# A change to a kernel

A Trainium2 kernel in Tile for eight cores. Each change is traced through the code before it is run; then its result is given, and at the end why.

## The inputs

From the reference program:

~~~python
D_MODEL = 1024
BATCH = 1
SEQ = 256
DEPTH = 1
DEC_BATCH = 1
DEC_SEQ = 1024
PAST_LEN = 128
N_META = 16
GRID_W = 64
HEAD_DIM = 64
ATTN_WIDTH = D_MODEL // 2
N_Q_HEADS = ATTN_WIDTH // HEAD_DIM
N_KV_HEADS = N_Q_HEADS // 4
Q_PER_KV = N_Q_HEADS // N_KV_HEADS
KV_WIDTH = N_KV_HEADS * HEAD_DIM
FOURIER_WIDTH = D_MODEL // 2
N_FOURIER_GROUPS = 4
FOURIER_GROUP = FOURIER_WIDTH // N_FOURIER_GROUPS
D_FF = -(-(8 * D_MODEL) // (3 * 256)) * 256
IN_WIDTH = ATTN_WIDTH + 2 * KV_WIDTH + FOURIER_WIDTH + 2 * D_MODEL
ROPE_AXIS_DIM = HEAD_DIM // 2
ROPE_THETA = 10000.0
Q_BLOCK = 128
EPS = 1e-6
kernel_name = "hybrid_fnet_gqa_axial_rope_encoder"
_drawn_inputs = setup_float32
def setup_float32(seed: int = 0) -> dict:
    key = jax.random.key(0)
    ks = jax.random.split(key, 14)
    def w(k, shape, fan_in, extra=1.0):
        return jax.random.normal(k, shape, jnp.float32) * (fan_in ** -0.5) * extra
    def gain(k, shape):
        return 1.0 + 0.02 * jax.random.normal(k, shape, jnp.float32)
    return {
        "x_prompt": jax.random.normal(ks[0], (BATCH, SEQ, D_MODEL), jnp.float32),
        "x_sample": jax.random.normal(ks[1], (DEC_BATCH, DEC_SEQ, D_MODEL), jnp.float32),
        "meta_tokens": jax.random.normal(ks[2], (N_META, D_MODEL), jnp.float32),
        "norm_mix_g": gain(ks[3], (DEPTH, D_MODEL)),
        "w_in": w(ks[4], (DEPTH, D_MODEL, IN_WIDTH), D_MODEL),
        "q_norm_g": gain(ks[5], (DEPTH, HEAD_DIM)),
        "k_norm_g": gain(ks[6], (DEPTH, HEAD_DIM)),
        "w_attn_o": w(ks[7], (DEPTH, ATTN_WIDTH, D_MODEL), ATTN_WIDTH),
        "w_four_o": w(ks[8], (DEPTH, FOURIER_WIDTH, D_MODEL), FOURIER_WIDTH),
        "w_out": w(ks[9], (DEPTH, D_MODEL, D_MODEL), D_MODEL),
        "norm_ffn_g": gain(ks[10], (DEPTH, D_MODEL)),
        "w_ffn_in": w(ks[11], (DEPTH, D_MODEL, 2 * D_FF), D_MODEL),
        "w_ffn_out": w(ks[12], (DEPTH, D_FF, D_MODEL), D_FF),
        "final_norm_g": gain(ks[13], (D_MODEL,)),
    }
def setup_float32(seed=0):
    import zlib
    import numpy as np
    out = dict(_drawn_inputs(seed))
    spreads = {}
    factors = {'norm_mix_g': 6.827,
     'q_norm_g': 8.0,
     'k_norm_g': 8.0,
     'norm_ffn_g': 4.168,
     'final_norm_g': 2.739}
    for name, (base, spread) in spreads.items():
        noise = np.random.default_rng([zlib.crc32(name.encode()), seed]).standard_normal(out[name].shape)
        drawn = base * np.exp(spread * noise) if base else spread * noise
        out[name] = __import__('jax').numpy.asarray(drawn.astype(out[name].dtype))
    for name, factor in factors.items():
        out[name] = (out[name] * factor).astype(out[name].dtype)
    return out
def setup_inputs():
    return {k: jnp.asarray(v).astype(jnp.bfloat16) for k, v in setup_float32(0).items()}
~~~

## The kernel

This version passes the check below. Lines that stand in the diff are not repeated here, as marked.

~~~python
import numpy as np
# ... lines 2 to 7 stand in the diff
F32 = mybir.dt.float32
ACT = mybir.ActivationFunctionType
ALU = mybir.AluOpType
AX = mybir.AxisListType
NT = 160
# ... lines 13 to 19 stand in the diff
    ones = np.ones((128, 128))
    blk = np.kron(np.eye(2), np.ones((64, 64)))
    cb = np.concatenate([ident, ones, blk], 1).astype(bf)
    d = np.arange(128)
    perm = np.zeros((128, 128))
    perm[d, np.where(d % 32 < 16, d + 16, d - 16)] = 1.0
    a2 = 2 * np.pi * (np.outer(d, d) % 128) / 128
    cf = np.concatenate([perm, np.cos(a2) / np.sqrt(128), -np.sin(a2) / np.sqrt(128)], 1).astype(np.float16)
    inv = 1.0 / (10000.0 ** (np.arange(0, 32, 2) / 32.0))
    rope = np.zeros((8, 128, 2, NX))
    css = np.zeros((8, 128, 8, 256))
    csm = np.zeros((8, 16, 320))
    csp = np.zeros((8, 128, 2, 64))
    for r in range(8):
        ts = 128 * r + np.arange(128)
        tp = 32 * r + np.arange(32)
        row = np.concatenate([ts // 64, tp // 64, np.full(16, -1)]).astype(np.float64)
        col = np.concatenate([ts % 64, tp % 64, np.arange(16)]).astype(np.float64)
        dd = d % 64
        fr = inv[dd % 16]
        ang = np.where((dd < 32)[:, None], fr[:, None] * row[None], fr[:, None] * col[None])
        rope[r, :, 0] = np.cos(ang)
        rope[r, :, 1] = np.sin(ang) * np.where(dd % 32 < 16, -1.0, 1.0)[:, None]
        l = 16 + ts
        n = np.arange(1040)
        an = 2 * np.pi * (np.outer(n, l) % 1040) / 1040
        cs = np.concatenate([np.cos(an), np.sin(an)], 1) / np.sqrt(1040)
        css[r] = cs[16:].reshape(8, 128, 256).transpose(1, 0, 2)
        csm[r, :, :256] = cs[:16]
        l = 16 + tp
        n = np.arange(272)
        an = 2 * np.pi * (np.outer(n, l) % 272) / 272
        cs = np.concatenate([np.cos(an), np.sin(an)], 1) / np.sqrt(272)
# ... lines 53 to 58 stand in the diff
    nc = tc.nc
    cb_n, cf_n, rope_n, css_n, csm_n, csp_n = _consts()
    cb_d = nc.inline_tensor(cb_n, name="c_cb")
    cf_d = nc.inline_tensor(cf_n, name="c_cf")
    rope_d = nc.inline_tensor(rope_n, name="c_rope")
    css_d = nc.inline_tensor(css_n, name="c_css")
    csm_d = nc.inline_tensor(csm_n, name="c_csm")
    csp_d = nc.inline_tensor(csp_n, name="c_csp")
    pid = nc.sync.partition_id()
    from contextlib import ExitStack
    with ExitStack() as es:
        cp = es.enter_context(tc.tile_pool(name="cp", bufs=1))
        wk = es.enter_context(tc.tile_pool(name="wk", bufs=2))
        pp = es.enter_context(tc.tile_pool(name="pp", bufs=1, space=bass.MemoryType.PSUM))
# ... lines 73 to 80 stand in the diff
        cb = cp.tile([128, 3, 128], BF, name="cb")
        nc.sync.dma_start(out=cb[:], in_=cb_d[:, :].rearrange("p (a b) -> p a b", a=3))
        cf = cp.tile([128, 3, 128], F16, name="cf")
        nc.scalar.dma_start(out=cf[:], in_=cf_d[:, :].rearrange("p (a b) -> p a b", a=3))
        gal = cp.tile([32, 128], BF, name="gal")
        nc.vector.memset(gal[:], 0.0)
        for i, nm in enumerate(("norm_mix_g", "norm_ffn_g", "final_norm_g")):
            a = ins[nm][0] if nm != "final_norm_g" else ins[nm]
            nc.scalar.dma_start(out=gal[8 * i:8 * i + 8], in_=a.rearrange("(k p) -> k p", p=128))
        for i, nm in enumerate(("q_norm_g", "k_norm_g")):
            for h in range(2):
                nc.scalar.dma_start(out=gal[24 + i:25 + i, 64 * h:64 * h + 64], in_=ins[nm][:, :])
        ident = cb[:, 0, :]
        ones = cb[:, 1, :]
# ... lines 95 to 114 stand in the diff
            for k in range(4):
                kk = hf * 4 + k
                nc.tensor.transpose(pt[:, k, 0:128], xs[:, kk * 128:(kk + 1) * 128], ident)
                nc.tensor.transpose(pt[:, k, 128:176], xp[:, kk * 128:(kk + 1) * 128], ident[0:48, 0:48])
            nc.vector.tensor_copy(out=xT[:, hf * 4:hf * 4 + 4, :], in_=pt[:])
            nc.scalar.activation(sq[:, hf * 4:hf * 4 + 4, :], pt[:], ACT.Square)
        ptg = pA([128, 32], BF, name="ptg")
        nc.tensor.transpose(ptg[:], gal[:], ident[0:32, 0:32])
        g = cp.tile([128, 32], F32, name="g")
        nc.vector.tensor_copy(out=g[:], in_=ptg[:])
        gb = cp.tile([128, 2], F16, name="gb")
        nc.vector.tensor_copy(out=gb[:], in_=ptg[:, 24:26])
        pgp = pA([128, 2], F32, name="pgp")
        nc.tensor.matmul(pgp[:], lhsT=perm, rhs=gb[:], start=True, stop=True)
        gpm = cp.tile([128, 2], F32, name="gpm")
        nc.vector.tensor_copy(out=gpm[:], in_=pgp[:])
        def rstd_of(sq_t, n, width, name):
            ps = pA([128, width], F32, name="ss" + name)
            for k in range(n):
                nc.tensor.matmul(ps[:], lhsT=ones, rhs=sq_t[:, k, :], start=(k == 0), stop=(k == n - 1))
            ln = wk.tile([128, width], F32, name="ln" + name, bufs=1)
            nc.scalar.activation(ln[:], ps[:], ACT.Ln, bias=eps[:], scale=1.0 / 1024)
            r = cp.tile([128, width], F32, name="r" + name)
            nc.scalar.activation(r[:], ln[:], ACT.Exp, scale=-0.5)
            return r
        r1 = rstd_of(sq, 8, NX, "1")
        hT = cp.tile([128, 8, NX], F16, name="hT", tag="hT")
        for k in range(8):
            nc.vector.scalar_tensor_tensor(out=hT[:, k, :], in0=xT[:, k, :], scalar=g[:, k:k + 1], in1=r1[:], op0=ALU.mult, op1=ALU.mult)
        def rope_block(src, nb, width, gi, out):
            sqk = wk.tile([128, nb, width], BF, name="sqk%d" % nb, bufs=1)
            nc.scalar.activation(sqk[:], src, ACT.Square)
            ps = pA([128, nb, width], F32, name="psn")
            nc.tensor.matmul(ps[:], lhsT=blk, rhs=sqk[:], start=True, stop=True)
            ln = wk.tile([128, nb, width], F32, name="lnk%d" % nb, bufs=1)
            nc.scalar.activation(ln[:], ps[:], ACT.Ln, bias=eps[:], scale=1.0 / 64)
            rs = wk.tile([128, nb, width], F32, name="rsk%d" % nb, bufs=1)
            nc.scalar.activation(rs[:], ln[:], ACT.Exp, scale=-0.5)
            qn = wk.tile([128, nb, width], F16, name="qn%d" % nb, bufs=1)
            nc.vector.tensor_tensor(out=qn[:], in0=src, in1=rs[:], op=ALU.mult)
            pr = pA([128, nb, width], F32, name="psr")
            nc.tensor.matmul(pr[:], lhsT=perm, rhs=qn[:], start=True, stop=True)
            t1 = wk.tile([128, nb, width], F32, name="t1%d" % nb, bufs=1)
            t2 = wk.tile([128, nb, width], F32, name="t2%d" % nb, bufs=1)
            for b in range(nb):
                nc.vector.scalar_tensor_tensor(out=t1[:, b, :], in0=qn[:, b, :], scalar=g[:, 24 + gi:25 + gi], in1=rope[:, 0, 0:width], op0=ALU.mult, op1=ALU.mult)
                nc.vector.scalar_tensor_tensor(out=t2[:, b, :], in0=pr[:, b, :], scalar=gpm[:, gi:gi + 1], in1=rope[:, 1, 0:width], op0=ALU.mult, op1=ALU.mult)
            nc.vector.tensor_tensor(out=out, in0=t1[:], in1=t2[:], op=ALU.add)
# ... lines 163 to 209 stand in the diff
        w_ao = w_aof[:, 0]
        w_fo = w_aof[:, 1]
        for h in range(2):
            nc.sync.dma_start(out=w_aof[64 * h:64 * h + 64, 0], in_=ins["w_attn_o"][0, 256 * h:256 * h + 256, :].rearrange("(b d) f -> d b f", d=64))
# ... lines 214 to 238 stand in the diff
        for kv in range(2):
            lo = 64 * kv
            sm = pA([128, 4, 16], F32, name="sm")
            for b in range(4):
                nc.tensor.matmul(sm[:, b, :], lhsT=qT[lo:lo + 64, b, 0:128], rhs=kT[lo:lo + 64, 160:176], start=True, stop=True)
            nc.vector.reduce_max(mm_[:, 4 * kv:4 * kv + 4], sm[:], axis=AX.X)
# ... lines 245 to 251 stand in the diff
                S = pp.tile([128, 1024], F32, name="S", tag="S", bufs=2)
                for c in range(2):
                    nc.tensor.matmul(S[:, c * 512:c * 512 + 512], lhsT=qT[lo:lo + 64, b, 0:128], rhs=kA[lo:lo + 64, c * 4:c * 4 + 4, 0:128], start=True, stop=True)
                m1 = wk.tile([128, 1], F32, name="m1")
                nc.vector.reduce_max(m1[:], S[:], axis=AX.X)
                nm = wk.tile([128, 1], F32, name="nm")
                nc.vector.tensor_scalar(out=nm[:], in0=m1[:], scalar1=mm_[:, h:h + 1], scalar2=-0.125, op0=ALU.max, op1=ALU.mult)
                P = wk.tile([128, 1024], BF, name="P")
                s1_ = wk.tile([128, 1], F32, name="s1_")
                s2_ = wk.tile([128, 1], F32, name="s2_")
                nc.scalar.activation(P[:], S[:], ACT.Exp, bias=nm[:], scale=0.125, accum_out=s1_[:])
                nc.scalar.activation(PM[:, b, :], smS[:, h, :], ACT.Exp, bias=nm[:], scale=0.125, accum_out=s2_[:])
                rc = wk.tile([128, 1], F32, name="rc")
# ... lines 265 to 271 stand in the diff
                for c in range(8):
                    nc.tensor.transpose(T[:, c, :], P2[:, c * 128:c * 128 + 128], ident)
                nc.vector.tensor_copy(out=PT[:, 0:4, b, :], in_=T[:, 0:4, :])
                nc.scalar.copy(out=PT[:, 4:8, b, :], in_=T[:, 4:8, :])
            pm = pA([16, 4, 128], BF, name="pm")
            for b in range(4):
                nc.tensor.transpose(pm[:, b, :], PM[:, b, :], ident)
            PTm = wk.tile([16, 4, 128], BF, name="PTm")
# ... lines 280 to 286 stand in the diff
            lo = 64 * kv
            S = pA([128, 272], F32, name="Sp")
            nc.tensor.matmul(S[:, 0:256], lhsT=qP[lo:lo + 64].rearrange("p b q -> p (b q)"), rhs=kA[lo:lo + 64, :, 128:160], start=True, stop=True)
            nc.tensor.matmul(S[:, 256:272], lhsT=qP[lo:lo + 64].rearrange("p b q -> p (b q)"), rhs=kT[lo:lo + 64, 160:176], start=True, stop=True)
            m1 = wk.tile([128, 1], F32, name="m1")
            nc.vector.reduce_max(m1[:], S[:], axis=AX.X)
            nm = wk.tile([128, 1], F32, name="nm")
            nc.vector.tensor_scalar(out=nm[:], in0=m1[:], scalar1=-0.125, scalar2=None, op0=ALU.mult)
            P = wk.tile([128, 272], BF, name="Pp")
            s1_ = wk.tile([128, 1], F32, name="s1_")
            nc.scalar.activation(P[:], S[:], ACT.Exp, bias=nm[:], scale=0.125, accum_out=s1_[:])
            rr = wk.tile([128, 1], F32, name="rr")
            nc.vector.reciprocal(out=rr[:], in_=s1_[:])
            P2 = wk.tile([128, 272], BF, name="P2p")
            nc.vector.tensor_scalar(out=P2[:], in0=P[:], scalar1=rr[:], scalar2=None, op0=ALU.mult)
            T = pA([128, 3, 128], BF, name="Tp")
            nc.tensor.transpose(T[:, 0, :], P2[:, 0:128], ident)
            nc.tensor.transpose(T[:, 1, :], P2[:, 128:256], ident)
            nc.tensor.transpose(T[0:16, 2, :], P2[:, 256:272], ident)
            PTp = wk.tile([128, 3, 128], BF, name="PTp")
            nc.vector.tensor_copy(out=PTp[:, 0:2], in_=T[:, 0:2])
# ... lines 308 to 326 stand in the diff
            nc.tensor.matmul(py[:, 0:128], lhsT=cf[:, 1, :], rhs=ab[:, 0:128], start=True, stop=False)
            nc.tensor.matmul(py[:, 0:128], lhsT=cf[:, 2, :], rhs=ab[:, 128:256], start=False, stop=True)
# ... lines 329 to 335 stand in the diff
            for m in range(mn):
                cs = slice((m0 + m) * 128, (m0 + m) * 128 + 128)
                for k in range(4):
                    nc.tensor.matmul(pa[:, m, :], lhsT=w_ao[:, k, cs], rhs=oT[:, k, :], start=(k == 0), stop=(k == 3))
                for k in range(4):
                    nc.tensor.matmul(pb[:, m, :], lhsT=w_fo[:, k, cs], rhs=yT[:, k, :], start=(k == 0), stop=(k == 3))
            t1 = wk.tile([128, 3, NT], BF, name="g1")
            t2 = wk.tile([128, 3, NT], BF, name="g2")
            nc.vector.scalar_tensor_tensor(out=t1[:, 0:mn], in0=tg[:, m0:m0 + mn, :], scalar=1.0, in1=pa[:, 0:mn], op0=ALU.add, op1=ALU.mult)
            nc.vector.scalar_tensor_tensor(out=t2[:, 0:mn], in0=tg[:, 8 + m0:8 + m0 + mn, :], scalar=1.0, in1=pb[:, 0:mn], op0=ALU.add, op1=ALU.mult)
            nc.vector.tensor_tensor(out=mg[:, m0:m0 + mn, :], in0=t1[:, 0:mn], in1=t2[:, 0:mn], op=ALU.add)
        x2 = cp.tile([128, 8, NT], F32, name="x2")
        sq2 = cp.tile([128, 8, NT], BF, name="sq2", tag="sq")
        for (m0, mn) in chunks(8, 3):
            px = pA([128, 3, NT], F32, name="px")
            for m in range(mn):
                cs = slice((m0 + m) * 128, (m0 + m) * 128 + 128)
                for k in range(8):
# ... lines 354 to 404 stand in the diff
            s0, s1 = cc.sems
            i0 = cc.remote_dma_broadcast_einops(oA[:], os_[:], remote_sem=s0, repeat="R p f -> S p R f")
            i1 = cc.remote_dma_broadcast_einops(oP[:], op_[:], remote_sem=s1, repeat="R p f -> S p R f")
            cc.wait_inc(s0, i0, acquire=[oA[:]])
            cc.wait_inc(s1, i1, acquire=[oP[:]])
        nc.sync.dma_start(out=outs[1][0].rearrange("(r p) f -> p r f", p=128), in_=oA[:])
        nc.scalar.dma_start(out=outs[0][0].rearrange("(r p) f -> p r f", p=32), in_=oP[:])
~~~

## The check

Each version is built for the chip and then run in the instruction-level simulator with its race detector on. The run must end, and the outputs must be finite and agree with the reference within bounds. A version can fail by a data race, a semaphore race, a deadlock, NaN or inf, wrong values, a read of memory that it has not written, or a refusal by the build. The simulator fills memory that was never written with NaN and refuses most reads of bytes that still belong to an earlier tile. Tile gives a tile its slot at its first write; tiles of one tag take their slots in the order in which the code first writes them, while other ready work may be reordered; a deadlock over slots is found when the kernel is built.

## Change 1, to the kernel above

~~~diff
--- before.py
+++ after.py
@@ -2,6 +2,7 @@
 import ml_dtypes
 from concourse import mybir
 import concourse.bass as bass
+from concourse.libnrt import PhysicalAddress, get_dma_mask_from_physical, logical_to_physical_core_id
 A8 = ("core_a", "core_b", "hbm")
 BF = mybir.dt.bfloat16
 F16 = mybir.dt.float16
@@ -13,7 +14,7 @@
 NX = 176
 GROUPS = [list(range(8))]
 def input_shard_spec():
-    return {"x_sample": (None, A8, None), "x_prompt": (None, A8, None)}
+    return {"x_sample": (None, A8, None), "x_prompt": (None, A8, None), "w_ffn_out": (None, "hbm", None)}
 def _consts():
     bf = ml_dtypes.bfloat16
     ident = np.eye(128)
@@ -53,6 +54,11 @@
         csp[r] = cs[16:].reshape(2, 128, 64).transpose(1, 0, 2)
         csm[r, :, 256:] = cs[:16]
     return cb, cf, rope.astype(np.float16), css.astype(np.float16), csm.astype(np.float16), csp.astype(np.float16)
+def peer(arm, rank):
+    lg = arm.logical - arm.logical % 8 + rank
+    phys = logical_to_physical_core_id(lg, arm.node_id_4 & 1, trn_type="TRN2")
+    pa = PhysicalAddress.from_phys(phys)
+    return dict(pid=pa.pnc, routing_id=pa.rid, dma_engine_mask=get_dma_mask_from_physical(arm.pa.phys, phys))
 def chunks(n, c):
     return [(i, min(c, n - i)) for i in range(0, n, c)]
 def kernel(tc, ins, outs):
@@ -73,8 +79,8 @@
         wp = es.enter_context(tc.tile_pool(name="wp", bufs=1))
         def pA(shape, dt=F32, name="pa"):
             return pp.tile(shape, dt, name=name, tag="A", bufs=3)
-        xs = cp.tile([128, 1024], BF, name="xs")
-        xp = cp.tile([48, 1024], BF, name="xp")
+        xs = cp.tile([128, 1024], BF, name="xs", tag="xs")
+        xp = cp.tile([48, 1024], BF, name="xp", tag="xp")
         nc.sync.dma_start(out=xs[:], in_=ins["x_sample"][0])
         nc.scalar.dma_start(out=xp[0:32], in_=ins["x_prompt"][0])
         nc.scalar.dma_start(out=xp[32:48], in_=ins["meta_tokens"][:, :])
@@ -95,20 +101,22 @@
         blk = cb[:, 2, :]
         perm = cf[:, 0, :]
         w_in = ins["w_in"][0].rearrange("(k p) f -> p k f", p=128)
-        w_kvf = wp.tile([128, 8, 768], BF, name="w_kvf")
-        nc.sync.dma_start(out=w_kvf[:, :, 0:256], in_=w_in[:, :, 512:768])
-        nc.sync.dma_start(out=w_kvf[:, :, 256:768], in_=w_in[:, :, 768:1280])
-        w_q = wp.tile([128, 8, 512], BF, name="w_q", tag="ring", bufs=4)
+        w_kv = wp.tile([128, 8, 256], BF, name="w_kv")
+        nc.sync.dma_start(out=w_kv[:], in_=w_in[:, :, 512:768])
+        rope = cp.tile([128, 2, NX], F16, name="rope")
+        nc.sync.dma_start(out=rope[:], in_=rope_d[bass.ds(pid, 1)].squeeze(0))
+        w_q = wp.tile([128, 8, 512], BF, name="w_q", tag="ring", bufs=7)
         nc.sync.dma_start(out=w_q[:], in_=w_in[:, :, 0:512])
-        w_qp = wp.tile([128, 8, 4, 2, 64], BF, name="w_qp", tag="ring", bufs=4)
+        w_qp = wp.tile([128, 8, 4, 2, 64], BF, name="w_qp", tag="ring", bufs=7)
         for k in range(8):
             e = nc.gpsimd if k % 2 else nc.vector
             e.tensor_copy(out=w_qp[:, k], in_=w_q[:, k, :].rearrange("p (g b d) -> p b g d", g=2, b=4))
-        rope = cp.tile([128, 2, NX], F16, name="rope")
-        nc.sync.dma_start(out=rope[:], in_=rope_d[bass.ds(pid, 1)].squeeze(0))
+        w_f = wp.tile([128, 8, 512], BF, name="w_f", tag="late2")
+        nc.sync.dma_start(out=w_f[:], in_=w_in[:, :, 768:1280])
+        nc.scalar.preload_act_table_set("natural_log_exp_and_others")
         eps = cp.tile([128, 1], F32, name="eps")
         nc.vector.memset(eps[:], 1e-6)
-        xT = cp.tile([128, 8, NX], BF, name="xT")
+        xT = cp.tile([128, 8, NX], BF, name="xT", tag="xT")
         sq = cp.tile([128, 8, NX], BF, name="sq", tag="sq")
         for hf in range(2):
             pt = pA([128, 4, NX], BF, name="ptx")
@@ -163,47 +171,73 @@
         kT = cp.tile([128, NX], F16, name="kT")
         pk = pA([128, 1, NX], F32, name="pk")
         for k in range(8):
-            nc.tensor.matmul(pk[:, 0, :], lhsT=w_kvf[:, k, 0:128], rhs=hT[:, k, :], start=(k == 0), stop=(k == 7))
+            nc.tensor.matmul(pk[:, 0, :], lhsT=w_kv[:, k, 0:128], rhs=hT[:, k, :], start=(k == 0), stop=(k == 7))
         rope_block(pk[:], 1, NX, 1, kT[:].unsqueeze(1))
-        vfs = cp.tile([128, 640], BF, name="vfs")
-        vfp = cp.tile([32, 640], BF, name="vfp")
+        vs = cp.tile([128, 128], BF, name="vs")
+        vp = cp.tile([32, 128], BF, name="vp")
+        fs = cp.tile([128, 512], BF, name="fs")
+        fp = cp.tile([32, 512], BF, name="fp")
         vfm = cp.tile([16, 640], BF, name="vfm")
         for (t0, tn) in ((0, 128), (128, 48)):
             pv = pA([128, 128], F32, name="pv")
-            pf = pA([128, 512], F32, name="pf")
             for k in range(8):
-                nc.tensor.matmul(pv[0:tn], lhsT=hT[:, k, t0:t0 + tn], rhs=w_kvf[:, k, 128:256], start=(k == 0), stop=(k == 7))
-            for k in range(8):
-                nc.tensor.matmul(pf[0:tn], lhsT=hT[:, k, t0:t0 + tn], rhs=w_kvf[:, k, 256:768], start=(k == 0), stop=(k == 7))
+                nc.tensor.matmul(pv[0:tn], lhsT=hT[:, k, t0:t0 + tn], rhs=w_kv[:, k, 128:256], start=(k == 0), stop=(k == 7))
             if t0 == 0:
-                nc.scalar.copy(out=vfs[:, 0:128], in_=pv[:])
-                nc.vector.tensor_copy(out=vfs[:, 128:640], in_=pf[:])
+                nc.vector.tensor_copy(out=vs[:], in_=pv[:])
             else:
-                nc.scalar.copy(out=vfp[:, 0:128], in_=pv[0:32])
-                nc.vector.tensor_copy(out=vfp[:, 128:640], in_=pf[0:32])
-                nc.scalar.copy(out=vfm[:, 0:128], in_=pv[32:48])
-                nc.vector.tensor_copy(out=vfm[:, 128:640], in_=pf[32:48])
+                nc.vector.tensor_copy(out=vp[:], in_=pv[0:32])
+                nc.vector.tensor_copy(out=vfm[:, 0:128], in_=pv[32:48])
         kA = cp.tile([128, 8, NT], F16, name="kA")
-        vfA = cp.tile([128, 8, 640], BF, name="vfA")
-        vfP = cp.tile([32, 8, 640], BF, name="vfP")
-        with tc.collective(replica_groups=GROUPS, shared_outs=[kA[:], vfA[:], vfP[:]], sems=3) as cc:
-            s0, s1, s2 = cc.sems
-            i0 = cc.remote_dma_broadcast_einops(kA[:], kT[:, 0:NT], remote_sem=s0, repeat="R p f -> S p R f")
-            i1 = cc.remote_dma_broadcast_einops(vfA[:], vfs[:], remote_sem=s1, repeat="R p f -> S p R f")
-            i2 = cc.remote_dma_broadcast_einops(vfP[:], vfp[:], remote_sem=s2, repeat="R p f -> S p R f")
-            cc.wait_inc(s0, i0, acquire=[kA[:]])
-            cc.wait_inc(s1, i1, acquire=[vfA[:]])
-            cc.wait_inc(s2, i2, acquire=[vfP[:]])
-        vfQ = cp.tile([128, 2, 640], BF, name="vfQ")
+        vA = cp.tile([128, 8, 128], BF, name="vA")
+        vP = cp.tile([32, 8, 128], BF, name="vP")
+        fA = cp.tile([128, 8, 512], BF, name="fA", tag="fA")
+        fP = cp.tile([32, 8, 512], BF, name="fP", tag="fP")
+        vQ = cp.tile([128, 2, 128], BF, name="vQ")
+        fQ = cp.tile([128, 2, 512], BF, name="fQ")
+        with tc.collective(replica_groups=GROUPS, shared_outs=[kA[:], vA[:], vP[:], fA[:], fP[:]], sems=5) as cc:
+            RP = "R p f -> S p R f"
+            i0 = cc.remote_dma_broadcast_einops(kA[:], kT[:, 0:NT], remote_sem=cc.sems[0], repeat=RP)
+            cc.wait_inc(cc.sems[0], i0, acquire=[kA[:]])
+            i1 = cc.remote_dma_broadcast_einops(vA[:], vs[:], remote_sem=cc.sems[1], repeat=RP)
+            cc.wait_inc(cc.sems[1], i1, acquire=[vA[:]])
+            i2 = cc.remote_dma_broadcast_einops(vP[:], vp[:], remote_sem=cc.sems[2], repeat=RP)
+            cc.wait_inc(cc.sems[2], i2, acquire=[vP[:]])
+            qT = cp.tile([128, 4, NT], F16, name="qT")
+            for hf in range(2):
+                pq = pA([128, 2, NT], F32, name="pq")
+                for b2 in range(2):
+                    b = hf * 2 + b2
+                    for k in range(8):
+                        lw = w_qp[:, k, b].rearrange("p g d -> p (g d)")
+                        nc.tensor.matmul(pq[:, b2, :], lhsT=lw, rhs=hT[:, k, 0:NT], start=(k == 0), stop=(k == 7))
+                rope_block(pq[:], 2, NT, 0, qT[:, hf * 2:hf * 2 + 2, :])
+            qP = cp.tile([128, 4, 32], F16, name="qP")
+            nc.gpsimd.tensor_copy(out=qP[:], in_=qT[:, :, 128:160])
+            for (t0, tn) in ((0, 128), (128, 48)):
+                pf = pA([128, 512], F32, name="pf")
+                for k in range(8):
+                    nc.tensor.matmul(pf[0:tn], lhsT=hT[:, k, t0:t0 + tn], rhs=w_f[:, k, :], start=(k == 0), stop=(k == 7))
+                if t0 == 0:
+                    nc.scalar.copy(out=fs[:], in_=pf[:])
+                else:
+                    nc.scalar.copy(out=fp[:], in_=pf[0:32])
+                    nc.scalar.copy(out=vfm[:, 128:640], in_=pf[32:48])
+            i3 = cc.remote_dma_broadcast_einops(fA[:], fs[:], remote_sem=cc.sems[3], repeat=RP)
+            cc.wait_inc(cc.sems[3], i3, acquire=[fA[:]])
+            i4 = cc.remote_dma_broadcast_einops(fP[:], fp[:], remote_sem=cc.sems[4], repeat=RP)
+            cc.wait_inc(cc.sems[4], i4, acquire=[fP[:]])
+            last_bc = cc.last_trigger
         for a in range(4):
-            nc.scalar.dma_start(out=vfQ[32 * a:32 * a + 32, :, :], in_=vfP[:].rearrange("p (b a) f -> p b a f", a=4)[:, :, a, :])
-        css = cp.tile([128, 8, 256], F16, name="css")
+            nc.scalar.dma_start(out=vQ[32 * a:32 * a + 32, :, :], in_=vP[:].rearrange("p (b a) f -> p b a f", a=4)[:, :, a, :])
+        for a in range(4):
+            nc.scalar.dma_start(out=fQ[32 * a:32 * a + 32, :, :], in_=fP[:].rearrange("p (b a) f -> p b a f", a=4)[:, :, a, :])
+        css = cp.tile([128, 8, 256], F16, name="css", tag="css")
         nc.sync.dma_start(out=css[:], in_=css_d[bass.ds(pid, 1)].squeeze(0))
         csm = cp.tile([16, 320], F16, name="csm")
         nc.sync.dma_start(out=csm[:], in_=csm_d[bass.ds(pid, 1)].squeeze(0))
         csp = cp.tile([128, 2, 64], F16, name="csp")
         nc.sync.dma_start(out=csp[:], in_=csp_d[bass.ds(pid, 1)].squeeze(0))
-        w_g = [wp.tile([128, 8, 512], BF, name="w_g%d" % i, tag="ring", bufs=4) for i in range(4)]
+        w_g = [wp.tile([128, 8, 512], BF, name="w_g%d" % i, tag="ring", bufs=7) for i in range(4)]
         for i in range(4):
             nc.sync.dma_start(out=w_g[i][:], in_=w_in[:, :, 1280 + 512 * i:1792 + 512 * i])
         w_aof = wp.tile([128, 2, 4, 1024], BF, name="w_aof", tag="late1")
@@ -214,25 +248,6 @@
         nc.sync.dma_start(out=w_aof[:, 1], in_=ins["w_four_o"][0].rearrange("(k p) f -> p k f", p=128))
         w_o = wp.tile([128, 8, 1024], BF, name="w_o", tag="late2")
         nc.sync.dma_start(out=w_o[:], in_=ins["w_out"][0].rearrange("(k p) f -> p k f", p=128))
-        qT = cp.tile([128, 4, NT], F16, name="qT")
-        for hf in range(2):
-            pq = pA([128, 2, NT], F32, name="pq")
-            for b2 in range(2):
-                b = hf * 2 + b2
-                for k in range(8):
-                    lw = w_qp[:, k, b].rearrange("p g d -> p (g d)")
-                    nc.tensor.matmul(pq[:, b2, :], lhsT=lw, rhs=hT[:, k, 0:NT], start=(k == 0), stop=(k == 7))
-            rope_block(pq[:], 2, NT, 0, qT[:, hf * 2:hf * 2 + 2, :])
-        qP = cp.tile([128, 4, 32], F16, name="qP")
-        nc.gpsimd.tensor_copy(out=qP[:], in_=qT[:, :, 128:160])
-        tg = cp.tile([128, 16, NT], BF, name="tg")
-        for (m0, mn) in chunks(16, 3):
-            pg = pA([128, 3, NT], F32, name="pg")
-            for m in range(mn):
-                mm = m0 + m
-                for k in range(8):
-                    nc.tensor.matmul(pg[:, m, :], lhsT=w_g[mm // 4][:, k, (mm % 4) * 128:(mm % 4) * 128 + 128], rhs=hT[:, k, 0:NT], start=(k == 0), stop=(k == 7))
-            nc.scalar.activation(tg[:, m0:m0 + mn, :], pg[:, 0:mn, :], ACT.Tanh, scale=0.5)
         oT = cp.tile([128, 4, NT], BF, name="oT")
         mm_ = cp.tile([128, 8], F32, name="mm_")
         smS = cp.tile([128, 8, 16], F32, name="smS")
@@ -245,7 +260,7 @@
             nc.scalar.copy(out=smS[:, 4 * kv:4 * kv + 4], in_=sm[:])
         for kv in range(2):
             lo = 64 * kv
-            PT = wk.tile([128, 8, 4, 128], BF, name="PT")
+            PT = wk.tile([128, 8, 4, 128], BF, name="PT", bufs=1)
             PM = wk.tile([128, 4, 16], BF, name="PM")
             for b in range(4):
                 h = kv * 4 + b
@@ -265,7 +280,7 @@
                 nc.vector.tensor_tensor(out=rc[:], in0=s1_[:], in1=s2_[:], op=ALU.add)
                 rr = wk.tile([128, 1], F32, name="rr")
                 nc.vector.reciprocal(out=rr[:], in_=rc[:])
-                P2 = wk.tile([128, 1024], BF, name="P2")
+                P2 = P
                 nc.vector.tensor_scalar(out=P2[:], in0=P[:], scalar1=rr[:], scalar2=None, op0=ALU.mult)
                 nc.gpsimd.tensor_scalar(out=PM[:, b, :], in0=PM[:, b, :], scalar1=rr[:], scalar2=None, op0=ALU.mult)
                 T = pp.tile([128, 8, 128], BF, name="T", tag="T", bufs=1)
@@ -280,7 +295,7 @@
             nc.scalar.copy(out=PTm[:], in_=pm[:])
             po = pA([128, 4, 128], F32, name="po")
             for c in range(8):
-                nc.tensor.matmul(po[lo:lo + 64], lhsT=vfA[:, c, lo:lo + 64], rhs=PT[:, c], start=(c == 0), stop=False)
+                nc.tensor.matmul(po[lo:lo + 64], lhsT=vA[:, c, lo:lo + 64], rhs=PT[:, c], start=(c == 0), stop=False)
             nc.tensor.matmul(po[lo:lo + 64], lhsT=vfm[:, lo:lo + 64], rhs=PTm[:], start=False, stop=True)
             nc.vector.tensor_copy(out=oT[lo:lo + 64, :, 0:128], in_=po[lo:lo + 64])
         for kv in range(2):
@@ -308,19 +323,19 @@
             nc.vector.tensor_copy(out=PTp[0:16, 2], in_=T[0:16, 2])
             po = pA([128, 4, 32], F32, name="pop")
             for c in range(2):
-                nc.tensor.matmul(po[lo:lo + 64], lhsT=vfQ[:, c, lo:lo + 64], rhs=PTp[:, c, :], start=(c == 0), stop=False)
+                nc.tensor.matmul(po[lo:lo + 64], lhsT=vQ[:, c, lo:lo + 64], rhs=PTp[:, c, :], start=(c == 0), stop=False)
             nc.tensor.matmul(po[lo:lo + 64], lhsT=vfm[:, lo:lo + 64], rhs=PTp[0:16, 2, :], start=False, stop=True)
             nc.vector.tensor_copy(out=oT[lo:lo + 64, :, 128:160], in_=po[lo:lo + 64])
         yT = cp.tile([128, 4, NT], BF, name="yT")
         for j in range(4):
-            fc = slice(128 + 128 * j, 256 + 128 * j)
+            fc = slice(128 * j, 128 * j + 128)
             pf = pA([128, 320], F32, name="pfo")
             for c in range(8):
-                nc.tensor.matmul(pf[:, 0:256], lhsT=vfA[:, c, fc], rhs=css[:, c, :], start=(c == 0), stop=False)
-            nc.tensor.matmul(pf[:, 0:256], lhsT=vfm[:, fc], rhs=csm[:, 0:256], start=False, stop=True)
+                nc.tensor.matmul(pf[:, 0:256], lhsT=fA[:, c, fc], rhs=css[:, c, :], start=(c == 0), stop=False)
+            nc.tensor.matmul(pf[:, 0:256], lhsT=vfm[:, 128 + 128 * j:256 + 128 * j], rhs=csm[:, 0:256], start=False, stop=True)
             for c in range(2):
-                nc.tensor.matmul(pf[:, 256:320], lhsT=vfQ[:, c, fc], rhs=csp[:, c, :], start=(c == 0), stop=False)
-            nc.tensor.matmul(pf[:, 256:320], lhsT=vfm[:, fc], rhs=csm[:, 256:320], start=False, stop=True)
+                nc.tensor.matmul(pf[:, 256:320], lhsT=fQ[:, c, fc], rhs=csp[:, c, :], start=(c == 0), stop=False)
+            nc.tensor.matmul(pf[:, 256:320], lhsT=vfm[:, 128 + 128 * j:256 + 128 * j], rhs=csm[:, 256:320], start=False, stop=True)
             ab = wk.tile([128, 320], BF, name="ab")
             nc.vector.tensor_copy(out=ab[:], in_=pf[:])
             py = pA([128, NT], F32, name="py")
@@ -329,7 +344,15 @@
             nc.tensor.matmul(py[:, 128:160], lhsT=cf[:, 1, :], rhs=ab[:, 256:288], start=True, stop=False)
             nc.tensor.matmul(py[:, 128:160], lhsT=cf[:, 2, :], rhs=ab[:, 288:320], start=False, stop=True)
             nc.vector.tensor_copy(out=yT[:, j, :], in_=py[:])
-        mg = cp.tile([128, 8, NT], BF, name="mg")
+        tg = cp.tile([128, 16, NT], BF, name="tg")
+        for (m0, mn) in chunks(16, 3):
+            pg = pA([128, 3, NT], F32, name="pg")
+            for m in range(mn):
+                mm = m0 + m
+                for k in range(8):
+                    nc.tensor.matmul(pg[:, m, :], lhsT=w_g[mm // 4][:, k, (mm % 4) * 128:(mm % 4) * 128 + 128], rhs=hT[:, k, 0:NT], start=(k == 0), stop=(k == 7))
+            nc.scalar.activation(tg[:, m0:m0 + mn, :], pg[:, 0:mn, :], ACT.Tanh, scale=0.5)
+        mg = cp.tile([128, 8, NT], BF, name="mg", tag="mg")
         for (m0, mn) in chunks(8, 3):
             pa = pA([128, 3, NT], F32, name="pao")
             pb = pA([128, 3, NT], F32, name="pfo2")
@@ -354,51 +377,106 @@
                     nc.tensor.matmul(px[:, m, :], lhsT=w_o[:, k, cs], rhs=mg[:, k, :], start=(k == 0), stop=(k == 7))
             nc.vector.scalar_tensor_tensor(out=x2[:, m0:m0 + mn, :], in0=px[:, 0:mn], scalar=0.5, in1=xT[:, m0:m0 + mn, 0:NT], op0=ALU.mult, op1=ALU.add)
             nc.scalar.activation(sq2[:, m0:m0 + mn, :], x2[:, m0:m0 + mn, :], ACT.Square)
+        xg2 = cp.tile([128, 8, NT], BF, name="xg2", tag="css")
+        for m in range(8):
+            nc.gpsimd.tensor_scalar(out=xg2[:, m, :], in0=x2[:, m, :], scalar1=g[:, 8 + m:9 + m], scalar2=None, op0=ALU.mult)
+        nc.scalar.preload_act_table_set("natural_log_exp_and_others")
         r2 = rstd_of(sq2, 8, NT, "2")
         h2 = cp.tile([128, 8, NT], F16, name="h2", tag="hT")
         for k in range(8):
             nc.vector.scalar_tensor_tensor(out=h2[:, k, :], in0=x2[:, k, :], scalar=g[:, 8 + k:9 + k], in1=r2[:], op0=ALU.mult, op1=ALU.mult)
-        act = cp.tile([128, 22, NT], BF, name="act")
+        par = pid % 2
         w_fi = ins["w_ffn_in"][0].rearrange("(k p) f -> p k f", p=128)
-        for (m0, mn) in chunks(22, 3):
-            wfs = [wp.tile([128, 8, 384], BF, name="wf", tag="ring", bufs=4) for u in range(2)]
+        wfi = []
+        for j, (m0, mn) in enumerate(chunks(11, 2)):
+            t = wp.tile([128, 2, 8, 256], BF, name="wfi", tag="ring", bufs=7)
             for u in range(2):
-                nc.sync.dma_start(out=wfs[u][:, :, 0:128 * mn], in_=w_fi[:, :, 2816 * u + 128 * m0:2816 * u + 128 * (m0 + mn)])
-            pg = pA([128, 3, NT], F32, name="pgt")
-            pu = pA([128, 3, NT], F32, name="pup")
-            for u, p in ((0, pg), (1, pu)):
+                nc.sync.dma_start(out=t[:, u, :, 0:128 * mn], in_=w_fi[:, :, bass.ds(par * 1408 + (2816 * u + 128 * m0), 128 * mn)])
+            wfi.append(t)
+        w_f2 = ins["w_ffn_out"][0].rearrange("(k p) f -> p k f", p=128)
+        wf2 = []
+        for j in range(4):
+            t = wp.tile([128, 11, 256], BF, name="wf2", tag="ring", bufs=7)
+            nc.sync.dma_start(out=t[:], in_=w_f2[:, :, 256 * j:256 * j + 256])
+            wf2.append(t)
+        h2r = cp.tile([128, 8, NT], F16, name="h2r")
+        rcv = cp.tile([128, 8, NT], BF, name="rcv")
+        pb = cp.tile([128, 8, NT], BF, name="pb", tag="xT")
+        acts2 = cp.tile([128, 2, 11, NT], BF, name="acts2", tag="fA")
+        acts = [acts2[:, 0], acts2[:, 1]]
+        with tc.collective(replica_groups=GROUPS, shared_outs=[h2r[:], rcv[:]], sems=4, alternate_barrier_sems=True) as cc:
+            def to_partner(dst, src, sem):
+                n = 0
+                for arm in tc.SwitchCoreId([mybir.EngineType.Pool], n=256):
+                    p = peer(arm, (arm.logical % 8) ^ 1)
+                    n = bin(p["dma_engine_mask"]).count("1")
+                    cc.remote_dma(dst, src, remote_sem=sem, **p)
+                cc.wait_inc(sem, n, acquire=[dst])
+            to_partner(h2r[:], h2[:], cc.sems[0])
+            for own in (1, 0):
+                src = xg2 if own else h2r
+                ac = acts[own]
+                for j, (m0, mn) in enumerate(chunks(11, 2)):
+                    pg = pA([128, 2, NT], F32, name="pgt")
+                    pu = pA([128, 2, NT], F32, name="pup")
+                    for u, p in ((0, pg), (1, pu)):
+                        for m in range(mn):
+                            for k in range(8):
+                                nc.tensor.matmul(p[:, m, :], lhsT=wfi[j][:, u, k, 128 * m:128 * m + 128], rhs=src[:, k, :], start=(k == 0), stop=(k == 7))
+                    sg = wk.tile([128, 2, NT], BF, name="sg")
+                    if own:
+                        rb = r2[:].unsqueeze(1).to_broadcast([128, mn, NT])
+                        gn = wk.tile([128, 2, NT], F32, name="gn")
+                        un = wk.tile([128, 2, NT], BF, name="un")
+                        nc.vector.tensor_tensor(out=gn[:, 0:mn], in0=pg[:, 0:mn], in1=rb, op=ALU.mult)
+                        nc.scalar.activation(sg[:, 0:mn], gn[:, 0:mn], ACT.Silu)
+                        nc.vector.tensor_tensor(out=un[:, 0:mn], in0=pu[:, 0:mn], in1=rb, op=ALU.mult)
+                        nc.vector.tensor_tensor(out=ac[:, m0:m0 + mn, :], in0=sg[:, 0:mn], in1=un[:, 0:mn], op=ALU.mult)
+                    else:
+                        nc.scalar.activation(sg[:, 0:mn], pg[:, 0:mn], ACT.Silu)
+                        nc.vector.tensor_tensor(out=ac[:, m0:m0 + mn, :], in0=sg[:, 0:mn], in1=pu[:, 0:mn], op=ALU.mult)
+            for i, (m0, mn) in enumerate(chunks(8, 3)):
+                py = pA([128, 3, NT], F32, name="pyp")
                 for m in range(mn):
-                    for k in range(8):
-                        nc.tensor.matmul(p[:, m, :], lhsT=wfs[u][:, k, 128 * m:128 * m + 128], rhs=h2[:, k, :], start=(k == 0), stop=(k == 7))
-            sg = wk.tile([128, 3, NT], BF, name="sg")
-            nc.scalar.activation(sg[:, 0:mn], pg[:, 0:mn], ACT.Silu)
-            nc.vector.tensor_tensor(out=act[:, m0:m0 + mn, :], in0=sg[:, 0:mn], in1=pu[:, 0:mn], op=ALU.mult)
-        w_f2 = ins["w_ffn_out"][0].rearrange("(k p) f -> p k f", p=128)
-        x3 = x2
-        sq3 = cp.tile([128, 8, NT], BF, name="sq3", tag="sq")
-        for m0 in range(0, 8, 2):
-            wos = [wp.tile([128, 11, 256], BF, name="wo", tag="ring", bufs=4) for u in range(2)]
-            for u in range(2):
-                nc.sync.dma_start(out=wos[u][:], in_=w_f2[:, 11 * u:11 * u + 11, 128 * m0:128 * m0 + 256])
-            py = pA([128, 2, NT], F32, name="pyo")
-            for m in range(2):
-                for k in range(22):
-                    nc.tensor.matmul(py[:, m, :], lhsT=wos[k // 11][:, k % 11, 128 * m:128 * m + 128], rhs=act[:, k, :], start=(k == 0), stop=(k == 21))
-            nc.vector.tensor_tensor(out=x3[:, m0:m0 + 2, :], in0=py[:], in1=x2[:, m0:m0 + 2, :], op=ALU.add)
-            nc.scalar.activation(sq3[:, m0:m0 + 2, :], x3[:, m0:m0 + 2, :], ACT.Square)
-        r3 = rstd_of(sq3, 8, NT, "3")
-        yo = cp.tile([128, 8, NT], BF, name="yo", tag="sq")
-        for k in range(8):
-            nc.vector.scalar_tensor_tensor(out=yo[:, k, :], in0=x3[:, k, :], scalar=g[:, 16 + k:17 + k], in1=r3[:], op0=ALU.mult, op1=ALU.mult)
-        os_ = cp.tile([128, 1024], BF, name="os_")
-        op_ = cp.tile([32, 1024], BF, name="op_")
+                    mm = m0 + m
+                    for k in range(11):
+                        nc.tensor.matmul(py[:, m, :], lhsT=wf2[mm // 2][:, k, 128 * (mm % 2):128 * (mm % 2) + 128], rhs=acts[0][:, k, :], start=(k == 0), stop=(k == 10))
+                nc.scalar.copy(out=pb[:, m0:m0 + mn, :], in_=py[:, 0:mn])
+                to_partner(rcv[:, m0:m0 + mn, :], pb[:, m0:m0 + mn, :], cc.sems[1 + i])
+                nc.gpsimd.tensor_tensor(out=x2[:, m0:m0 + mn, :], in0=x2[:, m0:m0 + mn, :], in1=rcv[:, m0:m0 + mn, :], op=ALU.add)
+            x3 = cp.tile([128, 8, NT], F32, name="x3", tag="fP")
+            sq3 = cp.tile([128, 8, NT], BF, name="sq3", tag="sq")
+            xg3 = cp.tile([128, 8, NT], BF, name="xg3", tag="mg")
+            for i, (m0, mn) in enumerate(chunks(8, 3)):
+                py = pA([128, 3, NT], F32, name="pyo")
+                for m in range(mn):
+                    mm = m0 + m
+                    for k in range(11):
+                        nc.tensor.matmul(py[:, m, :], lhsT=wf2[mm // 2][:, k, 128 * (mm % 2):128 * (mm % 2) + 128], rhs=acts[1][:, k, :], start=(k == 0), stop=(k == 10))
+                nc.vector.tensor_tensor(out=x3[:, m0:m0 + mn, :], in0=py[:, 0:mn], in1=x2[:, m0:m0 + mn, :], op=ALU.add)
+                nc.scalar.activation(sq3[:, m0:m0 + mn, :], x3[:, m0:m0 + mn, :], ACT.Square)
+                for m in range(mn):
+                    nc.vector.tensor_scalar(out=xg3[:, m0 + m, :], in0=x3[:, m0 + m, :], scalar1=g[:, 16 + m0 + m:17 + m0 + m], scalar2=None, op0=ALU.mult)
+        nc.scalar.preload_act_table_set("natural_log_exp_and_others")
+        rts = []
+        for (t0, tn) in ((0, 128), (128, 32)):
+            ps = pA([128, 1], F32, name="sst")
+            for k in range(8):
+                nc.tensor.matmul(ps[0:tn], lhsT=sq3[:, k, t0:t0 + tn], rhs=ones[:, 0:1], start=(k == 0), stop=(k == 7))
+            ln = wk.tile([128, 1], F32, name="lnt")
+            nc.scalar.activation(ln[0:tn], ps[0:tn], ACT.Ln, bias=eps[0:tn], scale=1.0 / 1024)
+            rt = wk.tile([128, 1], F32, name="rt")
+            nc.scalar.activation(rt[0:tn], ln[0:tn], ACT.Exp, scale=-0.5)
+            rts.append(rt)
+        os_ = cp.tile([128, 1024], BF, name="os_", tag="xs")
+        op_ = cp.tile([32, 1024], BF, name="op_", tag="xp")
         pts = pA([128, 8, 128], BF, name="pts")
         ptp = pA([32, 8, 128], BF, name="ptp")
         for k in range(8):
-            nc.tensor.transpose(pts[:, k, :], yo[:, k, 0:128], ident)
-            nc.tensor.transpose(ptp[:, k, :], yo[:, k, 128:160], ident)
-        nc.vector.tensor_copy(out=os_[:], in_=pts[:].rearrange("p a b -> p (a b)"))
-        nc.scalar.copy(out=op_[:], in_=ptp[:].rearrange("p a b -> p (a b)"))
+            nc.tensor.transpose(pts[:, k, :], xg3[:, k, 0:128], ident)
+            nc.tensor.transpose(ptp[:, k, :], xg3[:, k, 128:160], ident)
+        nc.vector.tensor_scalar(out=os_[:], in0=pts[:].rearrange("p a b -> p (a b)"), scalar1=rts[0][:], scalar2=None, op0=ALU.mult)
+        nc.scalar.activation(op_[:], ptp[:].rearrange("p a b -> p (a b)"), ACT.Copy, scale=rts[1][0:32])
         oA = wp.tile([128, 8, 1024], BF, name="oA", tag="late1")
         oP = wp.tile([32, 8, 1024], BF, name="oP", tag="late2")
         with tc.collective(replica_groups=GROUPS, shared_outs=[oA[:], oP[:]], sems=2) as cc:
~~~

### Trace

1. Hunks in order.
- Imports; `w_ffn_out` sharded over "hbm"; new helper `peer`.
- Tags xs, xp and xT.
- `w_kvf` split into `w_kv` and `w_f` (tag late2); ring goes from 4 to 7 buffers.
- V and F tiles split; one collective with five semaphores, with Q and F compute inside it.
- Gate block moved after the Fourier loop; PT at bufs=1; `P2 = P`.
- FFN split between partners: `xg2` (tag css), `acts2` (fA), `pb` (xT), `x3` (fP), `xg3` (mg), `h2r`, `rcv`, and a collective with four semaphores.
- Final norm applied per token after the transposes.

2. Shard shape. `w_ffn_out` has 2816 rows; if "hbm" has two members, the shard has 1408 = 11*128 rows, which `t = wp.tile([128, 11, 256]...` takes exactly. A8 has "hbm" last, and the passing code uses pid as the token-block index, so hbm is `pid % 2`. `par * 1408 + (2816 * u + 128 * m0)` ends at 1408+2816+1280+128 = 5632 for j=5, the width of w_ffn_in. Gate, up and output rows all name the same half of D_FF. Consistent.

3. Partner arithmetic. `acts[1]` comes from own tokens and `acts[0]` from `h2r`, the partner's normalised tokens. The `acts[0]` product goes into `pb`, which is sent to the partner's `rcv`. Then x2 += rcv and x3 = py(own) + x2: both halves plus the residual. Rank ^1 flips par, so the halves are complementary. The values hold.

4. Own path. `xg2 = x2*g` with no rstd; `r2` multiplies both gate and up after the matmul, before Silu on the gate. `r2` has equal rows on all partitions because `ones` is all ones, and it varies by token along the free axis, as `unsqueeze(1).to_broadcast` needs. This equals the old h2 path up to bf16 rounding.

5. Final norm. Each token's sum comes from `lhsT=sq3[:, k, t0:t0+tn], rhs=ones[:, 0:1]`, output [tn,1]: 128, then 32. `rt` has two buffers in wk, so `rts[0]` survives the second trip. After the transpose tokens are partitions, so a [P,1] scale is right. `ptp` has 32 partitions and `rts[1][0:32]` matches.

6. Ring slots. Order: w_q, w_qp, w_g0..3, wfi0..5, wf2_0..3, with 7 slots. wfi0 takes the seventh; wfi1..5 take those of w_q, w_qp and w_g0..2 as they free; wf2_0 takes w_g3's. wf2_1 needs wfi0 released, after the own=0 pass at j=0. Does that pass need wf2_1? No: it reads wfi0 and `h2r` only; wf2 is first read after all six j. wf2_2 and wf2_3 follow wfi1 and wfi2. The sync queue behind them has only the output DMA. No cycle. Bytes: wfi 2*8*256*2 = 8192, w_q 8192, wf2 5632.

7. Other tags. late2: w_f read by `pf` matmuls, then w_o, then oP. css (4096 B) is last read by the Fourier loop before xg2 (2560). fA 8192 holds acts2 at 7040; fP 8192 holds x3 at 5120, after the fQ DMAs read fP. xT is last read in forming x2, before `pb`. mg is read by `px` before xg3. hT is last read by the moved gate block, before h2. Each first write follows the old tile's last read in code, and releases carry the wait.

8. Could a remote write land on an earlier tile's bytes? `h2r` and `rcv` have their own tags; fA and fP are reused only after the local waits on sems[3] and sems[4], each met by the senders' data. oA and oP take late1 and late2, as before, under their own collective.

9. Space, bytes per partition.
- cp: xs, xp 4096; cb, cf 1536; gal 256; rope 704; xT, sq, hT 8448; r1, r2 1344; kT 352; vs, vp 512; fs, fp 2048; vfm 1280; kA 2560; vA, vP 4096; fA, fP 16384; vQ, fQ 2560; qT, qP 1536; css, csm, csp 4992; oT, yT 2560; smS 512; tg 5120; mg 2560; x2 5120; h2r, rcv 5120; small ones about 256. Sum 73952.
- wp: 4096 + 57344 + 16384 + 16384 = 94208.
- wk: rope blocks 9920; ln 1344; PT 8192; PM 256; P 4096; PTm 2048; Pp and P2p 2176; PTp 1536; ab 1280; g1, g2 3840; sg 1280; gn 2560; un 1280; scalars about 512. Sum 40320.
- Total 208480, against 208 KiB = 212992. The Trainium skill gives about 208 KiB usable, so roughly 4.4 KiB remain. Removing P2 and halving PT pays for gn, un and the ring.

10. PSUM. S takes 2*2 banks, T one, A three: eight. New A tiles: `pf` 2048 B, `pts` 2048 B, `pyp` 1920 B, all within a bank. rope_block uses pq, psn and psr, at most two of them live at once, and each later tile waits on an earlier release only.

11. In-place `P2 = P`: exact overlap, same dtype and pattern, so each element is read before its own write. The transposes read P afterwards; P has two buffers.

12. Pool legality. xg2, and x2 += rcv, are SBUF only; GpSimd cannot touch PSUM and does not here. Vector ops with `pg`, `pu` or `py` have one PSUM input each. The scalar copies from `pf[32:48]` to vfm at partition 0 use the same partitions as the old `pv[32:48]` copies. `op_` uses ACT.Copy with a [32,1] scale; ScalarE allows per-partition scale.

13. First collective. All semaphores are distinct, cc.sems[0..4], each with its own send and wait. vfm is written in both halves before attention reads it: 0:128 by vector, 128:640 by scalar. vQ and fQ DMAs follow the waits on vP and fP. Their four DMAs cover 32a..32a+31, a=0..3.

14. Second collective. Semaphores 0 for h2, 1 to 3 for chunks (3,3,2): one send and one wait each. Could Pool wait before it sends? `to_partner` emits the send arms first, then `wait_inc`, and both partners run the same order, so no cycle. The count `n` is the popcount of the mask, kept from the last arm. Partner arms are all of the form rank^1, an HBM-mate; unequal popcounts would break it, but the helper's body is unprinted.

15. Barrier reuse. Here a core exits after its partner alone, so a fast core may reach the third collective while another still leaves the second's barrier. `alternate_barrier_sems=True` separates those two. The third returns to the first's barrier only after the second's barrier showed all eight past the first, which waited for every sender. Closed on that reading.

16. Weighing. No printed line gives a certain fault. The riskiest new access is the partner's remote write into `rcv[:, m0:m0 + mn, :]` followed by the Pool add; `cc.wait_inc(sem, n, acquire=[dst])` on a separate semaphore per chunk closes it, provided `n` equals the engines' increments. Second is the space margin, about 4 KiB. The forecast is a pass, the main residual risk being a semaphore or build complaint around `to_partner`.

Verdict before the run: it passes the check (chance of passing: 72 in 100).

### Result

The version passed the check.

## Why change 1 passed

A near version failed with a semaphore race:

~~~text
concourse.bass_interp.WorkerRaceCondition: Worker process crashed during simulation: 1 (exit code 1), 2 (exit code 1), 3 (exit code 1), 4 (exit code 1), 7 (exit code 1), 8 (exit code 1)
[cut]
~~~

From that version to this one:

~~~diff
--- before.py
+++ after.py
@@ -405,5 +405,5 @@
         acts2 = cp.tile([128, 2, 11, NT], BF, name="acts2", tag="fA")
         acts = [acts2[:, 0], acts2[:, 1]]
-        with tc.collective(replica_groups=GROUPS, shared_outs=[h2r[:], rcv[:]], sems=4) as cc:
+        with tc.collective(replica_groups=GROUPS, shared_outs=[h2r[:], rcv[:]], sems=4, alternate_barrier_sems=True) as cc:
             def to_partner(dst, src, sem):
                 n = 0
~~~

The version holds where three collectives follow one another with unequal coupling. In the first, every core's `remote_dma_broadcast_einops` reaches all eight. In the second, `to_partner` sends only to rank `^ 1`, and the data counts on `cc.sems[0]` to `cc.sems[3]` come from that partner alone. `GROUPS` still spans eight cores, so the entry readiness signalling is shared by all, yet a pair can finish while another pair lags. A fast core can then signal readiness for the next collective while a slow core still uses the same barrier semaphores.

By its name, `alternate_barrier_sems=True` gives the middle collective different barrier semaphores from its neighbours; the builder's own code for it is not printed.

The near version differs in that argument only, and it was reported as a semaphore race. Its printed text is only `WorkerRaceCondition` with crashed workers 1, 2, 3, 4, 7 and 8, so the pair is not named. Likely it is one collective's barrier increments against a neighbouring collective's wait or clear of the same semaphore; the one-argument difference fixes the place, not the pair.

The deciding rule comes from the code difference, since the message names only a race: consecutive collectives need separate barrier semaphores where neither the data exchange nor anything else orders all members. The detector reports a remote increment that a wait did not count when it is ordered neither after that wait nor after the increments that the wait counted.

On a chip. No chip run of this version is shown, and a pass in the simulator leaves that open.

The trace in hindsight. Step 15 decided it, naming the early exit and `alternate_barrier_sems=True`. Its account of how the third collective returns to the first's barrier was a reading of unprinted builder behaviour; the passing run supports the outcome, not that reading.

Step 9 is false in "pays for gn, un and the ring": dropping `P2` and halving `PT` frees 4096 + 8192 = 12288 bytes, while three more ring slots, `gn` and `un` cost 24576 + 2560 + 1280 = 28416. Its total of 208480 recounts correctly.

Step 10 is false in "New A tiles: `pf` 2048 B, `pts` 2048 B": both stood in the earlier code at those shapes.

Step 14 closed on emission order, but `wait_inc` by default executes nothing itself and holds later uses of `dst`. Its "the helper's body is unprinted" is false of `peer`, whose body stands in the diff; what is not printed is `get_dma_mask_from_physical`, which makes the mask. The pass settles its popcount doubt and the space margin.

To carry over. When a collective over all eight cores carries only pairwise traffic between collectives that couple everyone, check that its barrier semaphores differ from its neighbours', since finishing with a partner does not show that the other cores have left the previous barrier.
